# Pass-table arithmetic moved from the vector engine to GpSimd, and the slot computation moved behind the first transposition

A Trainium2 kernel in raw Bass, reviewed for correctness before it was run.

## The reference

~~~python
import math
import jax, jax.numpy as jnp
from jax import lax
import numpy as np
D_MODEL = 1024
BATCH = 1
SEQ = 1024
DEPTH = 1
CHUNK = 64
MIX_WIDTH = D_MODEL
ATTN_WIDTH = MIX_WIDTH // 2
SSM_WIDTH = MIX_WIDTH - ATTN_WIDTH
HEAD_DIM = 64
N_HEADS = ATTN_WIDTH // HEAD_DIM
Q_BLOCK = 128
SSM_GROUP = 16
N_SSM_GROUPS = SSM_WIDTH // SSM_GROUP
SSM_STATE = 64
DT_MIN = 1e-3
DT_MAX = 1e-1
IN_WIDTH = 3 * ATTN_WIDTH + N_HEADS + SSM_WIDTH
N_EXPERTS = 32
TOP_K = 4
D_FF = D_MODEL
SWIGLU_LIMIT = 7.0
SWIGLU_ALPHA = 1.702
MOE_BLOCK = 128
PLE_DIM = 256
NORM_EPS = 1e-5
kernel_name = "hymba_s5_fox_moe_ple_encoder"
def rmsnorm(x, g):
    xf = x.astype(jnp.float32)
    y = xf * lax.rsqrt(jnp.mean(xf * xf, axis=-1, keepdims=True) + NORM_EPS)
    return (y * g.astype(jnp.float32)).astype(x.dtype)
def forgetting_attention(q, k, v, log_f):
    b, s, h, dh = q.shape
    n_blk = s // Q_BLOCK
    c_t = jnp.cumsum(log_f, axis=1).transpose(0, 2, 1)
    c_blocks = c_t.reshape(b, h, n_blk, Q_BLOCK).transpose(2, 0, 1, 3)
    q_blocks = q.reshape(b, n_blk, Q_BLOCK, h, dh).transpose(1, 0, 2, 3, 4)
    key_pos = jnp.arange(s)
    scale = dh ** -0.5
    def one_block(args):
        i, q_i, c_i = args
        q_pos = i * Q_BLOCK + jnp.arange(Q_BLOCK)
        logits = jnp.einsum('bqhd,bkhd->bhqk', q_i, k,
                            preferred_element_type=jnp.float32) * scale
        logits = logits + c_i[..., :, None] - c_t[..., None, :]
        logits = jnp.where(key_pos[None, :] <= q_pos[:, None], logits, -jnp.inf)
        w = jax.nn.softmax(logits, axis=-1)
        return jnp.einsum('bhqk,bkhd->bqhd', w.astype(v.dtype), v)
    out = lax.map(one_block, (jnp.arange(n_blk), q_blocks, c_blocks))
    return out.transpose(1, 0, 2, 3, 4).reshape(b, s, h, dh)
def s5_mixer(u, lam_re, lam_im, log_dt, b_re, b_im, c_re, c_im, d_skip, w_glu, b_glu):
    bsz, s, _ = u.shape
    f32 = jnp.float32
    uf = u.astype(f32).reshape(bsz, s, N_SSM_GROUPS, SSM_GROUP)
    dt = jnp.exp(log_dt.astype(f32))[:, None]
    lr = lam_re.astype(f32)
    li = lam_im.astype(f32)
    mag = jnp.exp(lr * dt)
    ab_re = mag * jnp.cos(li * dt)
    ab_im = mag * jnp.sin(li * dt)
    den = lr * lr + li * li
    nr = ab_re - 1.0
    z_re = (nr * lr + ab_im * li) / den
    z_im = (ab_im * lr - nr * li) / den
    br = b_re.astype(f32)
    bi = b_im.astype(f32)
    bb_re = z_re[..., None] * br - z_im[..., None] * bi
    bb_im = z_re[..., None] * bi + z_im[..., None] * br
    bu_re = jnp.einsum('bsgc,gpc->bsgp', uf, bb_re)
    bu_im = jnp.einsum('bsgc,gpc->bsgp', uf, bb_im)
    a_re = jnp.broadcast_to(ab_re, (1, s) + ab_re.shape)
    a_im = jnp.broadcast_to(ab_im, (1, s) + ab_im.shape)
    def combine(e1, e2):
        a1r, a1i, b1r, b1i = e1
        a2r, a2i, b2r, b2i = e2
        return (a2r * a1r - a2i * a1i,
                a2r * a1i + a2i * a1r,
                a2r * b1r - a2i * b1i + b2r,
                a2r * b1i + a2i * b1r + b2i)
    _, _, x_re, x_im = lax.associative_scan(combine, (a_re, a_im, bu_re, bu_im), axis=1)
    y = (jnp.einsum('bsgp,gcp->bsgc', x_re, c_re.astype(f32))
         - jnp.einsum('bsgp,gcp->bsgc', x_im, c_im.astype(f32)))
    y = y.reshape(bsz, s, SSM_WIDTH) + d_skip.astype(f32) * u.astype(f32)
    g = jax.nn.gelu(y)
    out = g * jax.nn.sigmoid(g @ w_glu.astype(f32) + b_glu.astype(f32))
    return out.astype(u.dtype)
def clamped_swiglu(gu):
    gate = jnp.minimum(gu[:, :D_FF], SWIGLU_LIMIT)
    up = jnp.clip(gu[:, D_FF:], -SWIGLU_LIMIT, SWIGLU_LIMIT)
    return gate * jax.nn.sigmoid(SWIGLU_ALPHA * gate) * (up + 1.0)
def moe_ffn(h, w_router, b_router, w_gu, b_gu, w_dn, b_dn):
    t, d = h.shape
    logits = (h @ w_router + b_router).astype(jnp.float32)
    top_val, top_idx = lax.top_k(logits, TOP_K)
    gates = jax.nn.softmax(top_val, axis=-1)
    n_assign = t * TOP_K
    flat_e = top_idx.reshape(-1)
    flat_tok = jnp.broadcast_to(jnp.arange(t, dtype=jnp.int32)[:, None], (t, TOP_K)).reshape(-1)
    flat_g = gates.reshape(-1)
    order = jnp.argsort(flat_e)
    se = flat_e[order]
    stok = flat_tok[order]
    sg = flat_g[order]
    counts = jnp.bincount(flat_e, length=N_EXPERTS)
    starts = jnp.cumsum(counts) - counts
    padded = (counts + MOE_BLOCK - 1) // MOE_BLOCK * MOE_BLOCK
    pad_end = jnp.cumsum(padded)
    pad_start = pad_end - padded
    dest = pad_start[se] + jnp.arange(n_assign) - starts[se]
    cap = n_assign + N_EXPERTS * MOE_BLOCK
    n_blocks = cap // MOE_BLOCK
    row_tok = jnp.full((cap,), t, dtype=jnp.int32).at[dest].set(stok)
    row_gate = jnp.zeros((cap,), jnp.float32).at[dest].set(sg)
    blk_expert = jnp.minimum(
        jnp.searchsorted(pad_end, jnp.arange(n_blocks) * MOE_BLOCK, side='right'),
        N_EXPERTS - 1)
    h_pad = jnp.concatenate([h, jnp.zeros((1, d), h.dtype)], axis=0)
    def expert_block(args):
        e, toks = args
        xb = h_pad[toks]
        act = clamped_swiglu(xb @ w_gu[e] + b_gu[e])
        return act @ w_dn[e] + b_dn[e]
    y = lax.map(expert_block, (blk_expert, row_tok.reshape(n_blocks, MOE_BLOCK)))
    y = y.reshape(cap, d) * row_gate[:, None].astype(y.dtype)
    return jnp.zeros((t + 1, d), y.dtype).at[row_tok].add(y)[:t]
def setup_inputs(seed: int = 0) -> dict:
    key = jax.random.key(seed)
    ks = jax.random.split(key, 32)
    f32 = jnp.float32
    nrm = lambda k, shape, scale: jax.random.normal(k, shape, f32) * scale
    G, P, C = N_SSM_GROUPS, SSM_STATE, SSM_GROUP
    x = nrm(ks[0], (BATCH, SEQ, D_MODEL), 1.0)
    p = nrm(ks[1], (DEPTH, BATCH, SEQ, PLE_DIM), 1.0)
    norm_mix_g = 1.0 + nrm(ks[2], (DEPTH, D_MODEL), 0.02)
    w_in = nrm(ks[3], (DEPTH, D_MODEL, IN_WIDTH), D_MODEL ** -0.5)
    b_f = jnp.linspace(1.0, 6.0, N_HEADS, dtype=f32)[None, :] + nrm(ks[4], (DEPTH, N_HEADS), 0.1)
    lam_re = -0.5 + nrm(ks[5], (DEPTH, G, P), 0.01)
    lam_im = jnp.broadcast_to(math.pi * jnp.arange(P, dtype=f32), (DEPTH, G, P)) + nrm(ks[6], (DEPTH, G, P), 0.01)
    log_dt = jax.random.uniform(ks[7], (DEPTH, G), f32, math.log(DT_MIN), math.log(DT_MAX))
    b_re = nrm(ks[8], (DEPTH, G, P, C), (2 * C) ** -0.5)
    b_im = nrm(ks[9], (DEPTH, G, P, C), (2 * C) ** -0.5)
    c_re = nrm(ks[10], (DEPTH, G, C, P), (2 * P) ** -0.5)
    c_im = nrm(ks[11], (DEPTH, G, C, P), (2 * P) ** -0.5)
    d_skip = nrm(ks[12], (DEPTH, SSM_WIDTH), 1.0)
    w_glu = nrm(ks[13], (DEPTH, SSM_WIDTH, SSM_WIDTH), SSM_WIDTH ** -0.5)
    b_glu = nrm(ks[14], (DEPTH, SSM_WIDTH), 0.01)
    attn_out_g = 1.0 + nrm(ks[15], (DEPTH, ATTN_WIDTH), 0.02)
    ssm_out_g = 1.0 + nrm(ks[16], (DEPTH, SSM_WIDTH), 0.02)
    w_out = nrm(ks[17], (DEPTH, MIX_WIDTH, D_MODEL), MIX_WIDTH ** -0.5)
    norm_ffn_g = 1.0 + nrm(ks[18], (DEPTH, D_MODEL), 0.02)
    w_router = nrm(ks[19], (DEPTH, D_MODEL, N_EXPERTS), D_MODEL ** -0.5)
    b_router = nrm(ks[20], (DEPTH, N_EXPERTS), 0.01)
    w_gu = nrm(ks[21], (DEPTH, N_EXPERTS, D_MODEL, 2 * D_FF), D_MODEL ** -0.5)
    b_gu = nrm(ks[22], (DEPTH, N_EXPERTS, 2 * D_FF), 0.01)
    w_dn = nrm(ks[23], (DEPTH, N_EXPERTS, D_FF, D_MODEL), D_FF ** -0.5)
    b_dn = nrm(ks[24], (DEPTH, N_EXPERTS, D_MODEL), 0.01)
    norm_ple_g = 1.0 + nrm(ks[25], (DEPTH, D_MODEL), 0.02)
    w_ple_gate = nrm(ks[26], (DEPTH, D_MODEL, D_MODEL), D_MODEL ** -0.5)
    w_ple_proj = nrm(ks[27], (DEPTH, PLE_DIM, D_MODEL), PLE_DIM ** -0.5)
    norm_final_g = 1.0 + nrm(ks[28], (D_MODEL,), 0.02)
    return {"x": x, "p": p, "norm_mix_g": norm_mix_g, "w_in": w_in, "b_f": b_f,
            "lam_re": lam_re, "lam_im": lam_im, "log_dt": log_dt,
            "b_re": b_re, "b_im": b_im, "c_re": c_re, "c_im": c_im,
            "d_skip": d_skip, "w_glu": w_glu, "b_glu": b_glu,
            "attn_out_g": attn_out_g, "ssm_out_g": ssm_out_g, "w_out": w_out,
            "norm_ffn_g": norm_ffn_g, "w_router": w_router, "b_router": b_router,
            "w_gu": w_gu, "b_gu": b_gu, "w_dn": w_dn, "b_dn": b_dn,
            "norm_ple_g": norm_ple_g, "w_ple_gate": w_ple_gate, "w_ple_proj": w_ple_proj,
            "norm_final_g": norm_final_g}
def reference(x, p, norm_mix_g, w_in, b_f, lam_re, lam_im, log_dt, b_re, b_im, c_re, c_im,
              d_skip, w_glu, b_glu, attn_out_g, ssm_out_g, w_out, norm_ffn_g,
              w_router, b_router, w_gu, b_gu, w_dn, b_dn,
              norm_ple_g, w_ple_gate, w_ple_proj, norm_final_g):
    bsz, s, d = x.shape
    split_at = [ATTN_WIDTH, 2 * ATTN_WIDTH, 3 * ATTN_WIDTH, 3 * ATTN_WIDTH + N_HEADS]
    for i in range(DEPTH):
        h = rmsnorm(x, norm_mix_g[i])
        proj = h @ w_in[i]
        q, k, v, f_logit, u = jnp.split(proj, split_at, axis=-1)
        q = q.reshape(bsz, s, N_HEADS, HEAD_DIM)
        k = k.reshape(bsz, s, N_HEADS, HEAD_DIM)
        v = v.reshape(bsz, s, N_HEADS, HEAD_DIM)
        log_f = jax.nn.log_sigmoid(f_logit.astype(jnp.float32) + b_f[i].astype(jnp.float32))
        attn = forgetting_attention(q, k, v, log_f).reshape(bsz, s, ATTN_WIDTH)
        ssm = s5_mixer(u, lam_re[i], lam_im[i], log_dt[i], b_re[i], b_im[i], c_re[i], c_im[i],
                       d_skip[i], w_glu[i], b_glu[i])
        mixed = jnp.concatenate([rmsnorm(attn, attn_out_g[i]), rmsnorm(ssm, ssm_out_g[i])], axis=-1)
        x = x + mixed @ w_out[i]
        h = rmsnorm(x, norm_ffn_g[i]).reshape(bsz * s, d)
        x = x + moe_ffn(h, w_router[i], b_router[i], w_gu[i], b_gu[i], w_dn[i], b_dn[i]).reshape(bsz, s, d)
        gate = jax.nn.sigmoid(rmsnorm(x, norm_ple_g[i]) @ w_ple_gate[i])
        x = x + gate * (p[i] @ w_ple_proj[i])
    return rmsnorm(x, norm_final_g)
_drawn_inputs = setup_inputs
def setup_inputs(seed=0):
    import zlib
    import numpy as np
    out = dict(_drawn_inputs(seed))
    spreads = {}
    factors = {'lam_re': 64.0,
     'b_glu': 6.499,
     'b_gu': 8.0,
     'b_dn': 8.0,
     'norm_ple_g': 50.784,
     'norm_final_g': 7.464,
     'b_re': 2.867,
     'c_im': 2.769}
    for name, (base, spread) in spreads.items():
        noise = np.random.default_rng([zlib.crc32(name.encode()), seed]).standard_normal(out[name].shape)
        drawn = base * np.exp(spread * noise) if base else spread * noise
        out[name] = __import__('jax').numpy.asarray(drawn.astype(out[name].dtype))
    for name, factor in factors.items():
        out[name] = (out[name] * factor).astype(out[name].dtype)
    return out
~~~

## The kernel before

This version passed the check below.

Parts that the change does not touch are left out, as marked.

~~~python
from contextlib import ExitStack
import math
import numpy as np
import concourse.bass as bass
from concourse import mybir
ALU = mybir.AluOpType
ACT = mybir.ActivationFunctionType
F32 = mybir.dt.float32
BF16 = mybir.dt.bfloat16
I32 = mybir.dt.int32
U32 = mybir.dt.uint32
AX_X = mybir.AxisListType.X
P = 128
D = 1024
T = 1024
KT = D // P
HEADS, DH = 8, 64
QT = T // P
CH = 8
NCH = T // CH
SSW = 512
SC = 16
NG = SSW // SC
GP = NG // 2
NB = 4
GB = GP // NB
E = 32
TOPK = 4
W = 256
FT = 8
WIDTHS = (96, 112, 120, 128, 144, 192, 224, 256)
GR = 32
ND = 4
DQ = D // ND
NGR = WIDTHS[0] // GR
NU = 2 * NGR
NW = len(WIDTHS)
MAXPASS = E + T * TOPK // W + NW - 1
ROWS = T * TOPK
EPS = 1e-5
FAR = 1e30
O_GMIX, O_GSSM, O_BGLU = 0, 8, 12
O_LR, O_LI, O_LDT = 16, 32, 48
O_BR, O_BI, O_CR, O_CI = 64, 320, 576, 832
O_GATT = 1088
O_GFFN = 1092
N_SMALL = 1100
O_ID, O_TRI, O_IOTA, O_PIDX, O_TID, O_QD, O_MA = 0, 128, 256, 384, 385, 393, 394
N_CONST = 522
PROJ = ([("u", t) for t in range(8)] + [("v", t) for t in range(8)] + [("f", n) for n in range(2)]
        + [("k", m, n) for m in range(4) for n in range(2)] + [("q", m, n) for m in range(4) for n in range(2)])
PIECES = [(k, b) for b in range(NB) for k in ("prep", "state", "out")]
PIECE_AFTER = {}
OUT_BANK = [0] * (NB - 1) + [6]
# ... lines 55 to 60 left out
WO_BANK = [0, 2, 4] + [2 * (w % 2) for w in range(3, 16)]
TILES = [(p, i) for p in range(HEADS // 2) for i in (0, 7, 1, 6, 2, 5, 3, 4)]
NT = len(TILES)
AHEAD = 3
UNITS = [sum(1 + (i >= 4) for _, i in TILES[:s]) for s in range(NT + 1)]
def turn_groups(i):
    return [(0, 0), (1, 0)] if i < 4 else [(0, 0), (0, 1), (1, 1), (1, 0)]
def build(nc, x_cm, x_tm, pT, small, consts, b_f, d_skipT, b_router, gains, w_in, w_glu, w_out,
          w_router, w_router_q, w_gu, w_dn, b_exp, b_gu, b_dn, w_ple_gate, w_ple_proj, out, hs, ys, cum):
    with ExitStack() as ctx:
        sem = {}
        def S(name):
            if name not in sem:
                sem[name] = ctx.enter_context(nc.semaphore(name))
            return sem[name]
        base = (nc.sbuf_base + 127) // 128 * 128
        R_Q = base
        R_H = R_Q + 32768
        R_K = R_H + 32768
        R_V = R_K + 32768
        R_PT = R_V + 16640
        R_U = R_PT + 18432
        R_S = R_U + 16384
        R_C = R_S + 48640
# ... lines 85 to 92 left out
        ps = ctx.enter_context(nc.psum_tensor("ps", [P, 8, 512], F32))
# ... lines 94 to 96 left out
        tri = cst[:, O_TRI:O_TRI + P]
        iota32 = cst[:, O_IOTA:O_IOTA + 32]
        iota = cst[:, O_IOTA:O_IOTA + P]
        pidx = cst[:, O_PIDX:O_PIDX + 1]
        tid = cst[:, O_TID:O_TID + 8]
        quad = cst[:, O_QD:O_QD + 1]
# ... lines 103 to 115 left out
        gates = sb("gates", [P, 8, TOPK])
        slots = sb("slots", [P, 8 * TOPK], U32)
        rowc = sb("rowc", [P, 4, 2], U32)
        first = sb("first", [1, 1], I32)
# ... lines 120 to 144 left out
        kA = at("kA", [P, HEADS // 2, T], F32, R_K)
        vA = at("vA", [P, QT, 512], F32, R_V)
        cumb = at("cumb", [P, 2, 2, T], F32, R_K + 16384)
        sc01 = at("sc01", [P, 2, 2, T], F32, R_Q)
# ... lines 149 to 187 left out
        rss = at("rss", [P, 16], F32, R_S + 47104)
        wout = at("wout", [P, KT, D], F32, R_V)
        x1 = at("x1", [P, 8, D], F32, R_Q)
        hn = at("hn", [P, 8, D], F32, R_S + 8192)
# ... lines 192 to 202 left out
        sm4 = at("sm4", [P, 8], F32, o); o += 32
        oh = at("oh", [P, 8, TOPK, 32], F32, o); o += 4096
        sel = at("sel", [P, 8, 32], F32, o); o += 1024
        prf = at("prf", [P, 8, 32], F32, o); o += 1024
        smap = at("smap", [P, 8, 32], F32, o); o += 1024
        rt = at("rt", [P, 16, 32], F32, o); o += 2048
        tabf = at("tabf", [P, 4], F32, o); o += 32
        psf = at("psf", [P, 32], F32, o); o += 128
        psi = at("psi", [P, 3, 32], I32, o); o += 384
        pcr = at("pcr", [P, 2, 32], F32, o); o += 256
        cmask = at("cmask", [P, NW, 33], F32, o); o += 1056
        cnum = at("cnum", [P, NW, 33], F32, o); o += 1056
        cend = at("cend", [P, NW, 33], F32, o); o += 1056
        ctot = at("ctot", [P, NW], F32, o); o += 32
        cwid = at("cwid", [P, NW, 33], F32, R_S + 46080)
        crow = at("crow", [P, NW, 33], F32, R_S + 47136)
        cown = at("cown", [P, NW, 33], F32, R_S + 24768)
        cbase = at("cbase", [P, NW, 33], F32, R_S + 25824)
        assert NW * 33 * 4 <= 1056
        slf = at("slf", [P, 32], F32, o); o += 128
        fold = at("fold", [P, 3, 32], F32, R_S + 48192)
        ssq = at("ssq", [P, 1], F32, R_S + 48576)
        sqd = at("sqd", [P, 2, 512], F32, R_H + 24576)
        csel = at("csel", [P, 9, 32], F32, R_V + 32768)
        before = at("before", [1, 32], F32, R_V + 33920)
        lgp = at("lgp", [P, 2, P], F32, R_V + 34048)
        assert o <= R_S
        o = R_V
        ohc = at("ohc", [P, 32, 2 * MAXPASS + 4], F32, o); o += 128 * (2 * MAXPASS + 4)
        ohr = at("ohr", [P, 32, P], F32, o); o += 16384
        ohp = at("ohp", [P, 8, TOPK, 32], F32, o); o += 4096
        smp = at("smp", [P, 8, 32], F32, R_S + 45056)
        assert o <= R_U
        wg = at("wg", [P, FT, KT, 2, P], F32, R_H)
        wd = at("wd", [P, 2, FT, 512], F32, R_H + 65536)
        o = R_U
        actT = at("actT", [P, FT, W], F32, o); o += 8192
        gb = at("gb", [P, 2, W], F32, o); o += 2048
        ub = at("ub", [P, 2, W], F32, o); o += 2048
        sg = at("sg", [P, 2, W], F32, o); o += 2048
        tb = at("tb", [P, 2, W], F32, o); o += 2048
        xg = at("xg", [P, 2, D], F32, o); o += 8192
        xT = at("xT", [P, KT, W], F32, o); o += 8192
        yb = at("yb", [P, 2, D], F32, o); o += 8192
        bin_ = at("bin_", [P, 16], F32, o); o += 64
# ... lines 248 to 276 left out
        def _(sp):
# ... lines 278 to 297 left out
            def cum_rows(p):
                sp.dma_start(cumb[:, p % 2, :, :], cum[2 * p:2 * p + 2, :].unsqueeze(0).to_broadcast([P, 2, T])).then_inc(S(f"cb_ld{p % 2}"), 16)
            cum_rows(0)
            toeplitz(2)
# ... lines 302 to 335 left out
            sp.wait_ge(S("rt_evac"), 8)
            sp.wait_ge(S("first_ready"), 1)
            e0 = sp.value_load(first[0:1, 0:1], min_val=0, max_val=E - 1)
            for f in range(4):
# ... lines 340 to 342 left out
            sp.wait_ge(S("tab_ld"), 16)
            npass = sp.value_load(passrow[0:1, 4 * NW - 1:4 * NW], min_val=T * TOPK // W, max_val=MAXPASS)
            def wait_at(name, value):
                sp.wait_ge(S(name), value)
                sp.sem_inc(S("passed"), 1)
            def table(b):
                e = sp.value_load(passrow[0:1, bass.ds(4 * b, 1)], min_val=0, max_val=E - 1)
# ... lines 350 to 381 left out
        def _(pool):
# ... lines 383 to 406 left out
            def bc(a, n):
                return a.unsqueeze(2).to_broadcast([P, GB, n, SC])
            def bt(a, n):
                return a.unsqueeze(3).to_broadcast([P, GB, n, SC])
            pool.wait_ge(S("coef_ready"), 1)
            for b in range(NB):
# ... lines 413 to 425 left out
                for k in range(7):
# ... lines 427 to 432 left out
                    link(g.tensor_tensor(q2, phi_i[:, :, 0:n], si, ALU.mult))
                    link(g.tensor_tensor(phi_r[:, :, n:2 * n], q1, q2, ALU.subtract))
                    g.tensor_tensor(q1, phi_r[:, :, 0:n], si, ALU.mult)
                    link(g.tensor_tensor(q2, phi_i[:, :, 0:n], sr, ALU.mult))
# ... lines 437 to 488 left out
                for a_ in range(2):
                    rows = scores_of(s)[:, a_, 0:(i + 1) * P]
                    g.tensor_scalar(rows, rows, rden[:, s % 4, a_:a_ + 1], 1.0, ALU.mult, ALU.mult).then_inc(S("pn_ready"), 1)
                if s % 2 == 0 and s < 16:
                    gelu_in(s // 2)
                if 17 <= s < 25:
                    gelu_out(s - 17)
                if s >= 11 and s % 8 == 3:
                    head_squares(s // 8 - 1)
            head_squares(3)
            def gather(half, rows, groups=4):
                for r in range(groups):
                    g.indirect_dma_start(xg[:, half, DQ * r:DQ * r + DQ], None, hs[:, :], bass.IndirectOffsetOnAxis(ap=rows[:, r, half:half + 1], axis=0)
                                         ).then_inc(S(f"rows{half}_ld"), 16)
            def bias_rows(e):
                for j in range(2):
                    pool.dma_start(bb[GR * j:GR * j + GR, :, :, :], b_gu[bass.ds(e, 1), :, :, j, :].to_broadcast([GR, 2, 2, 256])).then_inc(S("bb_ld"), 16)
            pool.wait_ge(S("x1_ready"), 8)
            link(g.tensor_tensor(hn[:, 7, :], x1[:, 7, :], gffn[:, :], ALU.mult))
            pool.wait_ge(S("rt_evac"), 8)
            g.tensor_scalar(hn[:, 7, :], hn[:, 7, :], rstd[:, 7:8], 1.0, ALU.mult, ALU.mult).then_inc(S("hn_ready"), 1)
            pool.wait_ge(S("hs_st"), 16 * 8)
            pool.wait_ge(S("first_ready"), 1)
            e0 = pool.value_load(first[0:1, 0:1], min_val=0, max_val=E - 1)
            pool.wait_ge(S("cnt_mm"), 4)
            bias_rows(e0)
            pool.dma_start(xg[96:P, 0, 3 * DQ:3 * DQ + 32], b_router[96:P, :]).then_inc(S("rows0_ld"), 16)
            pool.wait_ge(S("rowid_ready"), 2)
            gather(0, rowq, NGR)
            pool.dma_start(bin_[:, :], b_exp[bass.ds(e0, 1)].rearrange("o p c -> (o p) c")).then_inc(S("be_ld"), 16)
            pool.sem_inc(S("y_free"), 1)
            pool.wait_ge(S("tab_ld"), 16)
            npass = pool.value_load(passrow[0:1, 4 * NW - 1:4 * NW], min_val=T * TOPK // W, max_val=MAXPASS)
            def wait_at(name, value):
                pool.wait_ge(S(name), value)
                pool.sem_inc(S("passed"), 1)
            def gather_pass(b, ahead):
                n_then = pool.value_load(passrow[0:1, bass.ds(4 * b + 4 * ahead + 2, 1)], min_val=0, max_val=W)
                wait_at("xt_evac", b + ahead)
                g.tensor_copy(rowc[:, :, :], rowq[:, :, bass.ds(2 * b + 2 * ahead, 2)]).then_inc(S("rowc_ready"), 1)
                wait_at("rowc_ready", b + ahead)
                gather(0, rowc)
                with pool.If(n_then > P):
                    gather(1, rowc)
# ... lines 533 to 537 left out
            def serve_pass(b, narrow):
# ... lines 539 to 560 left out
                pool.wait_ge(S("y_st"), b * 64 + 64)
                pool.sem_inc(S("y_free"), 1)
            with pool.Fori(0, ends0) as b:
                serve_pass(b, True)
# ... lines 565 to 569 left out
            wait_at("rows1_ld", npass * 64 + 64)
            pool.wait_ge(S("slots_ready"), 1)
            for t in range(8):
                if t >= 2:
                    pool.wait_ge(S("x2_ready"), t - 1)
                for k in range(TOPK):
                    g.indirect_dma_start(yg[:, t % 2, k, :], None, ys[0:ROWS, :],
                                         bass.IndirectOffsetOnAxis(ap=slots[:, t * TOPK + k:t * TOPK + k + 1], axis=0)
                                         ).then_inc(S(f"yg_ld{t % 2}"), 16)
        @block.scalar
        def _(act):
# ... lines 581 to 694 left out
            a.activation(ssum[:, 7:8], ssum[:, 7:8], ACT.Sqrt).then_inc(S("row_sd"), 1)
            a.activation(selq[:, :, :, :], ident.rearrange("p (r j) -> p r j", r=4).unsqueeze(2).to_broadcast([P, 4, ND, 32]), ACT.Copy).then_inc(S("selq_ready"), 1)
            act.wait_ge(S("top_ready"), 1)
            a.activation(ex4[:, :, :], ex4[:, :, :], ACT.Exp).then_inc(S("ge_ready"), 1)
            act.wait_ge(S("cnt_mm"), 2)
            a.activation(smap[:, :, :].rearrange("p t e -> p (t e)"), ps[:, 0, 0:256], ACT.Copy).then_inc(S("rank_ready"), 1)
            act.wait_ge(S("rt_evac"), 9)
            act.wait_ge(S("hs_st"), 16 * 6)
            def gates_in(half, part):
                t = 4 * half + part
                for k in range(TOPK):
                    ins = a.activation(gsp[:, k, t, :], oh[:, t, k, :], ACT.Copy, scale=gates[:, t, k:k + 1])
                if part == 3:
                    ins.then_inc(S("gs_ready"), 1)
            def gates_turned(half):
                act.wait_ge(S("cnt_mm"), 3 + half)
# ... lines 711 to 754 left out
            act.wait_ge(S("gu_evac"), 2)
            act.sem_inc(S("y_evac"), 1)
            ends = [act.value_load(passrow[0:1, 4 * c + 3:4 * c + 4], min_val=c + 1, max_val=MAXPASS) for c in range(NW)]
            def y_narrow(b):
                act.wait_ge(S("y_free"), b + 1)
# ... lines 760 to 824 left out
        def _(dve):
# ... lines 826 to 833 left out
            C = lambda i: cf[:, i, :]
            tt = lambda o_, a_, b_, op: link(v.tensor_tensor(o_, a_, b_, op))
            def angles():
                dve.wait_ge(S("angle_step"), 1)
# ... lines 838 to 844 left out
                for dst, turn in ((4, 0.0), (5, 0.25)):
# ... lines 846 to 850 left out
                    link(v.tensor_scalar(C(10), C(10), turn * two_pi, 3.1415925, ALU.add, ALU.min))
                    ins = v.tensor_scalar(C(dst), C(10), -3.1415925, None, ALU.max)
                    if dst == 5:
                        ins.then_inc(S("angle_step"), 1)
                    else:
                        link(ins)
            def cmul(o_r, o_i, a_r, a_i, b_r, b_i, x, y):
                v.tensor_tensor(x, a_r, b_r, ALU.mult)
                link(v.tensor_tensor(y, a_i, b_i, ALU.mult))
                link(v.tensor_tensor(o_r, x, y, ALU.subtract))
                v.tensor_tensor(x, a_r, b_i, ALU.mult)
                link(v.tensor_tensor(y, a_i, b_r, ALU.mult))
# ... lines 863 to 867 left out
            def coefficients():
# ... lines 869 to 872 left out
                v.memset(pw_i[:, :, 0:1], 0.0)
                v.tensor_scalar(C(9), pw_r[:, :, 1], -1.0, None, ALU.add)
                v.tensor_tensor(C(10), lr, lr, ALU.mult)
                link(v.tensor_tensor(C(11), li, li, ALU.mult))
# ... lines 877 to 882 left out
                link(v.tensor_tensor(C(14), C(9), li, ALU.mult))
                tt(C(13), C(13), C(14), ALU.subtract)
                v.tensor_tensor(C(11), C(11), C(10), ALU.mult)
                link(v.tensor_tensor(C(13), C(13), C(10), ALU.mult))
                zr = C(11).unsqueeze(2).to_broadcast([P, GP, SC])
                zi = C(13).unsqueeze(2).to_broadcast([P, GP, SC])
                T1 = t1[:, 0:256].rearrange("p (g c) -> p g c", c=SC)
                T2 = t2[:, 0:256].rearrange("p (g c) -> p g c", c=SC)
# ... lines 891 to 895 left out
                link(v.tensor_tensor(T4, zi, br_, ALU.mult))
                v.tensor_tensor(br_, T1, T2, ALU.subtract)
                link(v.tensor_tensor(bi_, T3, T4, ALU.add))
                pr, pi = pw_r, pw_i
                x = lambda n: t1[:, 0:GP * n].rearrange("p (g n) -> p g n", n=n)
                y = lambda n: t2[:, 0:GP * n].rearrange("p (g n) -> p g n", n=n)
                for lo, n in ((1, 1), (2, 2), (4, 4)):
                    sr = pr[:, :, lo:lo + 1].to_broadcast([P, GP, n])
# ... lines 904 to 919 left out
            def batch_coef(b):
                gs = slice(GB * b, GB * b + GB)
                if b:
                    dve.wait_ge(S("sy_mm"), b)
                bc = lambda z, n: z.unsqueeze(2).to_broadcast([P, GB, n, SC])
                bt = lambda z, n: z.unsqueeze(3).to_broadcast([P, GB, n, SC])
                x = t1[:, :].rearrange("p (g t c) -> p g t c", g=GB, c=SC)
                y = t2[:, :].rearrange("p (g t c) -> p g t c", g=GB, c=SC)
                v.tensor_tensor(x, bc(cr_[:, gs], CH + 1), bt(pw_r[:, gs], CH + 1), ALU.mult)
                link(v.tensor_tensor(y, bc(ci_[:, gs], CH + 1), bt(pw_i[:, gs], CH + 1), ALU.mult))
                link(v.tensor_tensor(ca_r[:, :, :, :], x, y, ALU.subtract))
                x = t1[:, 0:512].rearrange("p (g t c) -> p g t c", g=GB, c=SC)
                y = t2[:, 0:512].rearrange("p (g t c) -> p g t c", g=GB, c=SC)
                v.tensor_tensor(x, bt(pv_r[:, gs], CH), bc(br_[:, gs], CH), ALU.mult)
                link(v.tensor_tensor(y, bt(pv_i[:, gs], CH), bc(bi_[:, gs], CH), ALU.mult))
                v.tensor_tensor(ba_r[:, :, :, :], x, y, ALU.subtract).then_inc(S("coef_r"), 1)
                link(v.tensor_copy(r8t[:, :, 1:NCH], cf[:, 3, gs].unsqueeze(2).to_broadcast([P, GB, NCH - 1])))
            def batch_scan(b):
                x = t1[:, 0:512].rearrange("p (g j) -> p g j", g=GB)
# ... lines 939 to 947 left out
                link(v.tensor_tensor(y, zr, phi_i[:, :, :], ALU.mult))
                link(v.tensor_tensor(v_i[:, :, :], x, y, ALU.subtract))
                fl = lambda z: z[:, :, :].rearrange("p g j -> p (g j)")
                v.tensor_tensor_scan(t1[:, 0:512], fl(r8t), fl(v_r), 0.0, ALU.mult, ALU.add)
                ins = v.tensor_tensor_scan(t2[:, 0:512], fl(r8t), fl(v_i), 0.0, ALU.mult, ALU.add)
                ins.then_inc(S("scan_done"), 1)
                dve.wait_ge(S("scan_done"), b + 1)
                v.tensor_tensor(v_r[:, :, :], phi_r[:, :, :], x, ALU.mult)
                link(v.tensor_tensor(v_i[:, :, :], phi_i[:, :, :], y, ALU.mult))
                v.tensor_tensor(xs_r[:, :, 1:NCH], v_r[:, :, 0:NCH - 1], v_i[:, :, 0:NCH - 1], ALU.subtract).then_inc(S("xr_ready"), 1)
            dve.wait_ge(S("aux_ld"), 16)
            for k in range(KT):
                dve.wait_ge(S("sq_ready"), k + 1)
                v.tensor_scalar(hT[:, k, :], hT[:, k, :], par[:, O_GMIX + k:O_GMIX + k + 1], None, ALU.mult).then_inc(S("h_ready"), 1)
                if k >= 2:
                    dve.wait_ge(S("sq_added"), k - 1)
# ... lines 964 to 982 left out
            for i, un in enumerate(PROJ):
                bank = 2 + i % 4
                if un[0] == "f":
# ... lines 986 to 995 left out
                    link(v.tensor_tensor(zh, zh, rbr[0:8, 512 * un[1]:512 * un[1] + 512], ALU.mult))
                    v.tensor_scalar(zh, zh, bf[:, 0:1], None, ALU.add).then_inc(S("pj_evac"), 1)
                    if un[1] == 1:
                        dve.wait_ge(S("pj_evac"), i + 1)
                        v.scalar_tensor_tensor(azf[:, :], zf[:, :], -1.0, zf[:, :], ALU.mult, ALU.max).then_inc(S("lf_in"), 1)
                        dve.wait_ge(S("lf_out"), 1)
                        link(v.scalar_tensor_tensor(azf[:, :], zf[:, :], 0.0, azf[:, :], ALU.min, ALU.subtract))
                        v.tensor_tensor_scan(zf[:, :], one8[:, :], azf[:, :], 0.0, ALU.mult, ALU.add).then_inc(S("cum_ready"), 1)
                if un[0] in "kq":
# ... lines 1005 to 1112 left out
            def logits(t):
# ... lines 1114 to 1122 left out
                link(v.tensor_copy(ix, i8[:, t, 0:TOPK]))
                link(v.tensor_tensor(oh[:, t, :, :], ix.unsqueeze(2).to_broadcast([P, TOPK, 32]),
                                     iota32.unsqueeze(1).to_broadcast([P, TOPK, 32]), ALU.is_equal))
                v.tensor_reduce(sel[:, t, :], oh[:, t, :, :].rearrange("p k e -> p e k"), AX_X, ALU.add).then_inc(S("sel_ready"), 1)
                if t == 7:
                    v.tensor_tensor(ex4[:, :, :], m8[:, :, 0:TOPK], m8[:, :, 0:1].to_broadcast([P, 8, TOPK]), ALU.subtract).then_inc(S("top_ready"), 1)
                dve.wait_ge(S("sel_ready"), t + 1)
                v.tensor_tensor(csel[:, t + 1, :], csel[:, t, :], sel[:, t, :], ALU.add).then_inc(S("cs_ready"), 1)
# ... lines 1131 to 1136 left out
            def router_turn(t):
# ... lines 1138 to 1140 left out
                turn_32(v, h2T[:, t % 2, :, :], hq[:, t % 2, :]).then_inc(S("ht_evac"), 1)
            link(v.tensor_reduce(fold[:, 0, :], ident.rearrange("p (j e) -> p e j", j=4), AX_X, ALU.add))
            link(v.tensor_copy(fold[:, 1:3, :], fold[:, 0:1, :].to_broadcast([P, 2, 32])))
            link(v.tensor_tensor(wr[:, :, :], wr[:, :, :], par[:, O_GFFN:O_GFFN + KT].unsqueeze(2).to_broadcast([P, KT, 32]), ALU.mult))
            for t in range(7):
                resid(t, 0)
# ... lines 1147 to 1169 left out
            for i, w in enumerate(WIDTHS):
                v.memset(cwid[:, i, :], float(w))
            link(v.memset(crow[:, :, 32:33], 0.0))
            dve.wait_ge(S("ge_ready"), 1)
            link(v.tensor_reduce(sm4[:, :], ex4[:, :, :], AX_X, ALU.add))
            link(v.reciprocal(sm4[:, :], sm4[:, :]))
            v.tensor_tensor(gates[:, :, :], ex4[:, :, :], sm4[:, :].unsqueeze(2).to_broadcast([P, 8, TOPK]), ALU.mult).then_inc(S("rt_evac"), 1)
            dve.wait_ge(S("cnt_mm"), 1)
            R = lambda i: rt[:, i, :]
            RW = R(5 + NW)
            tot = ps[:, 1, 352:384]
            v.tensor_copy(R(0), tot)
            link(v.tensor_scalar(R(2), tot, 0.0, None, ALU.is_gt))
            for i in range(1, T // W):
                link(v.scalar_tensor_tensor(R(2), R(0), float(W * i), R(2), ALU.is_gt, ALU.add))
            for i, w in enumerate(WIDTHS[:-1]):
                ins = v.scalar_tensor_tensor(R(5 + i), R(2), float(w), R(0), ALU.mult, ALU.is_lt)
            link(ins)
            link(v.tensor_scalar(RW, R(5), float(WIDTHS[1] - WIDTHS[0]), float(WIDTHS[0]), ALU.mult, ALU.add))
            for i in range(1, NW - 1):
                link(v.scalar_tensor_tensor(RW, R(5 + i), float(WIDTHS[i + 1] - WIDTHS[i]), RW, ALU.mult, ALU.add))
            v.tensor_scalar(cmask[:, 0, 0:32], R(5), -1.0, 1.0, ALU.mult, ALU.add)
            for i in range(1, NW - 1):
                v.tensor_tensor(cmask[:, i, 0:32], R(4 + i), R(5 + i), ALU.subtract)
            link(v.tensor_copy(cmask[:, NW - 1, 0:32], R(3 + NW)))
            v.tensor_tensor(crow[:, :, 0:32], cmask[:, :, 0:32], R(0).unsqueeze(1).to_broadcast([P, NW, 32]), ALU.mult)
            link(v.tensor_tensor(cnum[:, :, 0:32], cmask[:, :, 0:32], R(2).unsqueeze(1).to_broadcast([P, NW, 32]), ALU.mult))
            link(v.tensor_reduce(ctot[:, :], cnum[:, :, 0:32], AX_X, ALU.add))
            link(v.tensor_scalar(cnum[:, :, 32], ctot[:, :], 0.0, None, ALU.is_equal))
            fl = lambda z: z[:, :, :].rearrange("p c e -> p (c e)")
            one = ones[:, 0:1].to_broadcast([P, NW * 33])
            link(v.tensor_tensor_scan(fl(cend), one, fl(cnum), 0.0, ALU.mult, ALU.add))
            v.tensor_scalar(before[:, 0:31], cend[0:1, 0, 0:31], 0.0, None, ALU.is_le)
            link(v.tensor_tensor(cnum[:, :, :], cend[:, :, :], cnum[:, :, :], ALU.subtract))
            v.tensor_reduce(before[:, 31:32], before[:, 0:31], AX_X, ALU.add)
            dve.wait_ge(S("hs_st"), 16 * 6)
            link(v.tensor_tensor(cbase[:, :, 0:32], cmask[:, :, 0:32], cnum[:, :, 0:32], ALU.mult))
            v.tensor_copy(first[:, :], before[:, 31:32]).then_inc(S("first_ready"), 1)
            link(v.tensor_reduce(R(4), cbase[:, :, 0:32].rearrange("p c e -> p e c"), AX_X, ALU.add))
            sw = RW.unsqueeze(1).to_broadcast([P, 8, 32])
            dve.wait_ge(S("rank_ready"), 1)
            link(v.scalar_tensor_tensor(prf[:, :, :], sw, 1.0, smap[:, :, :], ALU.mult, ALU.is_le))
            for i in range(2, T // W):
                link(v.scalar_tensor_tensor(smp[:, :, :], sw, float(i), smap[:, :, :], ALU.mult, ALU.is_le))
                link(v.tensor_tensor(prf[:, :, :], prf[:, :, :], smp[:, :, :], ALU.add))
            link(v.tensor_scalar(R(1), RW, -1.0, float(W), ALU.mult, ALU.add))
            link(v.tensor_tensor(prf[:, :, :], prf[:, :, :], R(1).unsqueeze(1).to_broadcast([P, 8, 32]), ALU.mult))
            link(v.tensor_tensor(prf[:, :, :], smap[:, :, :], prf[:, :, :], ALU.add))
            link(v.scalar_tensor_tensor(smp[:, :, :], R(4).unsqueeze(1).to_broadcast([P, 8, 32]), float(W), prf[:, :, :], ALU.mult, ALU.add))
            link(v.tensor_tensor(ohp[:, :, :, :], oh[:, :, :, :], smp[:, :, :].unsqueeze(2).to_broadcast([P, 8, TOPK, 32]), ALU.mult))
            link(v.tensor_reduce(psf[:, :], ohp[:, :, :, :].rearrange("p t k e -> p (t k) e"), AX_X, ALU.add))
            link(v.tensor_copy(psi[:, 0, :], psf[:, :]))
            v.tensor_scalar(psi[:, 1, :], psi[:, 0, :], 7, None, ALU.logical_shift_right)
            link(v.tensor_scalar(psi[:, 2, :], psi[:, 0, :], P - 1, None, ALU.bitwise_and))
            link(v.tensor_copy(pcr[:, :, :], psi[:, 1:3, :]))
            nh = 2 * MAXPASS + 4
            for q in range(4):
                c = slice(8 * q, 8 * q + 8)
                v.tensor_tensor(ohr[:, c, :], pcr[:, 1, c].unsqueeze(2).to_broadcast([P, 8, P]), iota.unsqueeze(1).to_broadcast([P, 8, P]), ALU.is_equal)
                v.tensor_tensor(ohc[:, c, :], pcr[:, 0, c].unsqueeze(2).to_broadcast([P, 8, nh]),
                                     iota[:, 0:nh].unsqueeze(1).to_broadcast([P, 8, nh]), ALU.is_equal).then_inc(S("hot_ready"), 1)
            link(v.tensor_tensor_scan(fl(cbase), one, fl(crow), 0.0, ALU.mult, ALU.add))
            v.tensor_tensor(cbase[:, :, :], cbase[:, :, :], crow[:, :, :], ALU.subtract)
            v.tensor_scalar(ctot[:, :], iota[:, 0:NW], pidx, None, ALU.is_equal)
            link(v.tensor_scalar(cown[:, :, :], cnum[:, :, :], pidx, None, ALU.is_le))
            link(v.scalar_tensor_tensor(cown[:, :, :], cend[:, :, :], pidx, cown[:, :, :], ALU.is_gt, ALU.mult))
            v.tensor_tensor(ctot[:, :], ctot[:, :], cend[:, :, 32], ALU.mult)
            link(v.scalar_tensor_tensor(cnum[:, :, :], cnum[:, :, :], pidx, cwid[:, :, :], ALU.subtract, ALU.mult))
            v.tensor_tensor(cwid[:, :, :], cwid[:, :, :], cown[:, :, :], ALU.mult)
            v.tensor_tensor(cend[:, :, :], cbase[:, :, :], cnum[:, :, :], ALU.subtract)
            link(v.tensor_tensor(cnum[:, :, :], crow[:, :, :], cnum[:, :, :], ALU.add))
            v.tensor_tensor(cend[:, :, :], cend[:, :, :], cown[:, :, :], ALU.mult)
            link(v.tensor_tensor(cnum[:, :, :], cnum[:, :, :], cown[:, :, :], ALU.mult))
            v.memset(cown[:, :, 32:33], 0.0)
            link(v.tensor_tensor(cown[:, :, 0:32], cown[:, :, 0:32], iota32.unsqueeze(1).to_broadcast([P, NW, 32]), ALU.mult))
            v.tensor_reduce(tabf[:, 0:1], fl(cown), AX_X, ALU.add)
            v.tensor_reduce(tabf[:, 1:2], fl(cend), AX_X, ALU.add)
            v.tensor_reduce(tabf[:, 2:3], fl(cnum), AX_X, ALU.add)
            v.tensor_reduce(tabf[:, 3:4], ctot[:, :], AX_X, ALU.add)
            link(v.tensor_reduce(R(6 + NW)[:, 0:1], fl(cwid), AX_X, ALU.add))
            link(v.tensor_tensor(tabf[:, 2:3], tabf[:, 2:3], R(6 + NW)[:, 0:1], ALU.min))
            v.tensor_copy(passtab[:, :], tabf[:, :]).then_inc(S("tab_ready"), 1)
            dve.wait_ge(S("id_mm"), 1)
            v.tensor_copy(rowid[:, :], ps[:, 1, P - nh:P]).then_inc(S("rowid_ready"), 1)
            dve.wait_ge(S("id_mm"), 2)
            v.tensor_scalar(rowq[:, :, :], ps[:, 6, 0:4 * nh].rearrange("p (r n) -> p r n", n=nh), float(ND), quad, ALU.mult, ALU.add).then_inc(S("rowid_ready"), 1)
            dve.wait_ge(S("hs_st"), 16 * 8)
            link(v.memset(xg[:, 1, :], 0.0))
            v.memset(yb[:, 1, :], 0.0).then_inc(S("gu_evac"), 2)
            link(v.tensor_tensor(cmask[:, :, 0:32], cmask[:, :, 0:32], cbase[:, :, 0:32], ALU.mult))
            link(v.tensor_reduce(R(1), cmask[:, :, 0:32].rearrange("p c e -> p e c"), AX_X, ALU.add))
            link(v.tensor_tensor(smap[:, :, :], smap[:, :, :], R(1).unsqueeze(1).to_broadcast([P, 8, 32]), ALU.add))
            dve.wait_ge(S("gs_ready"), 2)
            link(v.tensor_tensor(oh[:, :, :, :], oh[:, :, :, :], smap[:, :, :].unsqueeze(2).to_broadcast([P, 8, TOPK, 32]), ALU.mult))
            link(v.tensor_reduce(slf[:, :], oh[:, :, :, :].rearrange("p t k e -> p (t k) e"), AX_X, ALU.add))
            v.tensor_copy(slots[:, :], slf[:, :]).then_inc(S("slots_ready"), 1)
            dve.wait_ge(S("slots_ready"), 1)
            dve.wait_ge(S("tab_ld"), 16)
            npass = dve.value_load(passrow[0:1, 4 * NW - 1:4 * NW], min_val=T * TOPK // W, max_val=MAXPASS)
            ends0 = dve.value_load(passrow[0:1, 3:4], min_val=1, max_val=MAXPASS)
            def turn_in(half):
                return v.transpose(xT[:, :, P * half:P * half + P].rearrange("p c (r j) -> p r c j", r=4),
                                   xg[:, half, :].rearrange("p (r c i) -> p r c i", r=4, i=32))
            dve.wait_ge(S("rows0_ld"), 64)
            v.transpose(xT[:, :, 0:GR * NGR].rearrange("p c (r j) -> p r c j", r=NGR),
                        xg[:, 0, 0:DQ * NGR].rearrange("p (r c i) -> p r c i", r=NGR, i=32)).then_inc(S("xt_evac"), 1)
            with dve.Fori(0, ends0) as b:
                dve.wait_ge(S("be_ld"), b * 16 + 16)
                dve.wait_ge(S("bb_ld"), b * 32 + 32)
                for ut in range(NU):
                    h, s, last = ut // NGR, ut % 2, ut == NU - 1
                    step = 3 if last else 1
                    done = b * FT + (FT if last else ut + 1)
                    dve.wait_ge(S("bu_mm"), b * NU + ut + 1)
                    if ut >= 3:
                        dve.wait_ge(S("at_turn"), b * NU + ut - 2)
                    v.tensor_tensor(gb[0:64, s, :], ps[0:64, s, 0:256], bb[:, 0, h, :], ALU.add)
                    v.tensor_tensor(ub[0:64, s, :], ps[64:128, s, 0:256], bb[:, 1, h, :], ALU.add).then_inc(S("gu_evac"), step)
                    dve.wait_ge(S("gu_evac"), done + 2)
                    v.tensor_scalar(gb[0:64, s, :], gb[0:64, s, :], 7.0, None, ALU.min).then_inc(S("g_ready"), step)
                    ins = v.tensor_scalar(ub[0:64, s, :], ub[0:64, s, :], 7.0, -7.0, ALU.min, ALU.max)
                    if last:
                        ins.then_inc(S("be_used"), 1)
                    dve.wait_ge(S("sig_ready"), b * FT + ut + 1)
                    v.tensor_tensor(tb[0:64, s, :], gb[0:64, s, :], sg[0:64, s, :], ALU.mult).then_inc(S("tb_ready"), step)
                    dve.wait_ge(S("tb_ready"), done)
                    v.scalar_tensor_tensor(actB[:, ut % 3, :], ub[0:64, s, :], 1.0, tb[0:64, s, :], ALU.add, ALU.mult).then_inc(S("act_ready"), step)
                dve.wait_ge(S("rows0_ld"), b * 64 + 128)
                turn_in(0).then_inc(S("xt_evac"), 1)
            with dve.Fori(ends0, npass) as b:
                dve.wait_ge(S("be_ld"), b * 16 + 16)
                v.tensor_copy(bcur[:, 0:8], bin_[:, 0:8])
                v.tensor_scalar(bcur[:, 8:16], bin_[:, 8:16], 1.0, None, ALU.add).then_inc(S("be_used"), 1)
                dve.wait_ge(S("be_used"), b + 1)
                def glu_out(f):
# ... lines 1305 to 1373 left out
        def _(pe):
# ... lines 1375 to 1627 left out
            def gates_turn(half):
                pe.wait_ge(S("gs_ready"), half + 1)
                for k in range(TOPK):
                    ins = m.matmul(ps[:, 7, half * P:half * P + P], gsp[:, k, 4 * half:4 * half + 4, :].rearrange("p t e -> p (t e)"), ident,
# ... lines 1632 to 1674 left out
            pe.wait_ge(S("tab_ld"), 16)
            ends = [pe.value_load(passrow[0:1, 4 * c + 3:4 * c + 4], min_val=c + 1, max_val=MAXPASS) for c in range(NW)]
            npass = ends[NW - 1]
            def expert_pass(b, w):
                pe.wait_ge(S("xt_evac"), b + 1)
# ... lines 1680 to 1728 left out
            def narrow_pass(b):
# ... lines 1730 to 1746 left out
                def turn_act(ut):
                    pe.wait_ge(S("act_ready"), b * FT + ut + 1)
                    if ut >= 2:
                        pe.wait_ge(S("ab_evac"), b * NU + ut - 1)
                    pe.sem_inc(S("passed"), 1)
                    ins = m.transpose(ps[:, 4 + ut % 2, 0:64], actB[:, ut % 3, 0:P], ident[0:64, 0:64])
                    if ut == NU - 2:
# ... lines 1754 to 1827 left out
def kernel(x, p, norm_mix_g, w_in, b_f, lam_re, lam_im, log_dt, b_re, b_im, c_re, c_im, d_skip, w_glu, b_glu,
# ... lines 1829 to 1832 left out
    A = np.asarray
# ... lines 1834 to 1871 left out
    for name, a in ins.items():
        arrays[f"in_{name}"] = cont(a)
        aps.append(nc.dram_tensor(f"in_{name}", a.shape, mybir.dt.from_np(a.dtype), kind="ExternalInput").ap())
    out = nc.dram_tensor("out", (P, 8, D), F32, kind="ExternalOutput").ap()
    hs = nc.dram_tensor("normalised_rows", (ND * T, DQ), F32).ap()
    ys = nc.dram_tensor("expert_rows", (ROWS + W, D), F32).ap()
    cum = nc.dram_tensor("gate_sums", (HEADS, T), F32).ap()
# ... lines 1879 to 1882 left out
~~~

## The change

The change shortens the vector engine's serial stretch between routing and the first expert pass. The class scan is issued early, and GpSimd then builds the ownership, base and end tables from `cbase`, `cnum`, `cend`, `crow` and `cwid` while the vector engine builds the one-hot row maps. GpSimd gets a scratch tile `cin`, because the fused compare-and-multiply becomes two instructions. The output-slot computation is not needed until the end, so it moves behind the first `xT` transposition and lets the first pass start sooner.

~~~diff
--- before.py
+++ after.py
@@ -222,8 +222,9 @@
         slf = at("slf", [P, 32], F32, o); o += 128
         fold = at("fold", [P, 3, 32], F32, R_S + 48192)
         ssq = at("ssq", [P, 1], F32, R_S + 48576)
         sqd = at("sqd", [P, 2, 512], F32, R_H + 24576)
+        cin = at("cin", [P, NW, 33], F32, R_V + 31008)
         csel = at("csel", [P, 9, 32], F32, R_V + 32768)
         before = at("before", [1, 32], F32, R_V + 33920)
         lgp = at("lgp", [P, 2, P], F32, R_V + 34048)
         assert o <= R_S
@@ -506,10 +507,27 @@
             pool.wait_ge(S("x1_ready"), 8)
             link(g.tensor_tensor(hn[:, 7, :], x1[:, 7, :], gffn[:, :], ALU.mult))
             pool.wait_ge(S("rt_evac"), 8)
             g.tensor_scalar(hn[:, 7, :], hn[:, 7, :], rstd[:, 7:8], 1.0, ALU.mult, ALU.mult).then_inc(S("hn_ready"), 1)
+            pool.wait_ge(S("first_ready"), 2)
+            pl = lambda z: z[:, :, :].rearrange("p c e -> p (c e)")
+            g.tensor_tensor(cbase[:, :, :], cbase[:, :, :], crow[:, :, :], ALU.subtract)
+            g.tensor_scalar(ctot[:, :], iota[:, 0:NW], pidx, 1.0, ALU.is_equal, ALU.mult)
+            g.tensor_scalar(cown[:, :, :], cnum[:, :, :], pidx, 1.0, ALU.is_le, ALU.mult)
+            link(g.tensor_scalar(cin[:, :, :], cend[:, :, :], pidx, 1.0, ALU.is_gt, ALU.mult))
+            g.tensor_tensor(ctot[:, :], ctot[:, :], cend[:, :, 32], ALU.mult)
+            g.tensor_tensor(cown[:, :, :], cown[:, :, :], cin[:, :, :], ALU.mult)
+            link(g.tensor_scalar(cnum[:, :, :], cnum[:, :, :], pidx, 1.0, ALU.subtract, ALU.mult))
+            link(g.tensor_tensor(cnum[:, :, :], cnum[:, :, :], cwid[:, :, :], ALU.mult))
+            g.tensor_tensor(cwid[:, :, :], cwid[:, :, :], cown[:, :, :], ALU.mult)
+            g.tensor_tensor(cend[:, :, :], cbase[:, :, :], cnum[:, :, :], ALU.subtract)
+            link(g.tensor_tensor(cnum[:, :, :], crow[:, :, :], cnum[:, :, :], ALU.add))
+            g.tensor_tensor(cend[:, :, :], cend[:, :, :], cown[:, :, :], ALU.mult)
+            link(g.tensor_tensor(cnum[:, :, :], cnum[:, :, :], cown[:, :, :], ALU.mult))
+            g.memset(cown[:, :, 32:33], 0.0)
+            link(g.tensor_tensor(cown[:, :, 0:32], cown[:, :, 0:32], iota32.unsqueeze(1).to_broadcast([P, NW, 32]), ALU.mult))
+            pool.sem_inc(S("tabs_ready"), 1)
             pool.wait_ge(S("hs_st"), 16 * 8)
-            pool.wait_ge(S("first_ready"), 1)
             e0 = pool.value_load(first[0:1, 0:1], min_val=0, max_val=E - 1)
             pool.wait_ge(S("cnt_mm"), 4)
             bias_rows(e0)
             pool.dma_start(xg[96:P, 0, 3 * DQ:3 * DQ + 32], b_router[96:P, :]).then_inc(S("rows0_ld"), 16)
@@ -1205,8 +1223,9 @@
             dve.wait_ge(S("hs_st"), 16 * 6)
             link(v.tensor_tensor(cbase[:, :, 0:32], cmask[:, :, 0:32], cnum[:, :, 0:32], ALU.mult))
             v.tensor_copy(first[:, :], before[:, 31:32]).then_inc(S("first_ready"), 1)
             link(v.tensor_reduce(R(4), cbase[:, :, 0:32].rearrange("p c e -> p e c"), AX_X, ALU.add))
+            v.tensor_tensor_scan(fl(cbase), one, fl(crow), 0.0, ALU.mult, ALU.add).then_inc(S("first_ready"), 1)
             sw = RW.unsqueeze(1).to_broadcast([P, 8, 32])
             dve.wait_ge(S("rank_ready"), 1)
             link(v.scalar_tensor_tensor(prf[:, :, :], sw, 1.0, smap[:, :, :], ALU.mult, ALU.is_le))
             for i in range(2, T // W):
@@ -1227,22 +1246,9 @@
                 c = slice(8 * q, 8 * q + 8)
                 v.tensor_tensor(ohr[:, c, :], pcr[:, 1, c].unsqueeze(2).to_broadcast([P, 8, P]), iota.unsqueeze(1).to_broadcast([P, 8, P]), ALU.is_equal)
                 v.tensor_tensor(ohc[:, c, :], pcr[:, 0, c].unsqueeze(2).to_broadcast([P, 8, nh]),
                                      iota[:, 0:nh].unsqueeze(1).to_broadcast([P, 8, nh]), ALU.is_equal).then_inc(S("hot_ready"), 1)
-            link(v.tensor_tensor_scan(fl(cbase), one, fl(crow), 0.0, ALU.mult, ALU.add))
-            v.tensor_tensor(cbase[:, :, :], cbase[:, :, :], crow[:, :, :], ALU.subtract)
-            v.tensor_scalar(ctot[:, :], iota[:, 0:NW], pidx, None, ALU.is_equal)
-            link(v.tensor_scalar(cown[:, :, :], cnum[:, :, :], pidx, None, ALU.is_le))
-            link(v.scalar_tensor_tensor(cown[:, :, :], cend[:, :, :], pidx, cown[:, :, :], ALU.is_gt, ALU.mult))
-            v.tensor_tensor(ctot[:, :], ctot[:, :], cend[:, :, 32], ALU.mult)
-            link(v.scalar_tensor_tensor(cnum[:, :, :], cnum[:, :, :], pidx, cwid[:, :, :], ALU.subtract, ALU.mult))
-            v.tensor_tensor(cwid[:, :, :], cwid[:, :, :], cown[:, :, :], ALU.mult)
-            v.tensor_tensor(cend[:, :, :], cbase[:, :, :], cnum[:, :, :], ALU.subtract)
-            link(v.tensor_tensor(cnum[:, :, :], crow[:, :, :], cnum[:, :, :], ALU.add))
-            v.tensor_tensor(cend[:, :, :], cend[:, :, :], cown[:, :, :], ALU.mult)
-            link(v.tensor_tensor(cnum[:, :, :], cnum[:, :, :], cown[:, :, :], ALU.mult))
-            v.memset(cown[:, :, 32:33], 0.0)
-            link(v.tensor_tensor(cown[:, :, 0:32], cown[:, :, 0:32], iota32.unsqueeze(1).to_broadcast([P, NW, 32]), ALU.mult))
+            dve.wait_ge(S("tabs_ready"), 1)
             v.tensor_reduce(tabf[:, 0:1], fl(cown), AX_X, ALU.add)
             v.tensor_reduce(tabf[:, 1:2], fl(cend), AX_X, ALU.add)
             v.tensor_reduce(tabf[:, 2:3], fl(cnum), AX_X, ALU.add)
             v.tensor_reduce(tabf[:, 3:4], ctot[:, :], AX_X, ALU.add)
@@ -1255,16 +1261,8 @@
             v.tensor_scalar(rowq[:, :, :], ps[:, 6, 0:4 * nh].rearrange("p (r n) -> p r n", n=nh), float(ND), quad, ALU.mult, ALU.add).then_inc(S("rowid_ready"), 1)
             dve.wait_ge(S("hs_st"), 16 * 8)
             link(v.memset(xg[:, 1, :], 0.0))
             v.memset(yb[:, 1, :], 0.0).then_inc(S("gu_evac"), 2)
-            link(v.tensor_tensor(cmask[:, :, 0:32], cmask[:, :, 0:32], cbase[:, :, 0:32], ALU.mult))
-            link(v.tensor_reduce(R(1), cmask[:, :, 0:32].rearrange("p c e -> p e c"), AX_X, ALU.add))
-            link(v.tensor_tensor(smap[:, :, :], smap[:, :, :], R(1).unsqueeze(1).to_broadcast([P, 8, 32]), ALU.add))
-            dve.wait_ge(S("gs_ready"), 2)
-            link(v.tensor_tensor(oh[:, :, :, :], oh[:, :, :, :], smap[:, :, :].unsqueeze(2).to_broadcast([P, 8, TOPK, 32]), ALU.mult))
-            link(v.tensor_reduce(slf[:, :], oh[:, :, :, :].rearrange("p t k e -> p (t k) e"), AX_X, ALU.add))
-            v.tensor_copy(slots[:, :], slf[:, :]).then_inc(S("slots_ready"), 1)
-            dve.wait_ge(S("slots_ready"), 1)
             dve.wait_ge(S("tab_ld"), 16)
             npass = dve.value_load(passrow[0:1, 4 * NW - 1:4 * NW], min_val=T * TOPK // W, max_val=MAXPASS)
             ends0 = dve.value_load(passrow[0:1, 3:4], min_val=1, max_val=MAXPASS)
             def turn_in(half):
@@ -1272,8 +1270,16 @@
                                    xg[:, half, :].rearrange("p (r c i) -> p r c i", r=4, i=32))
             dve.wait_ge(S("rows0_ld"), 64)
             v.transpose(xT[:, :, 0:GR * NGR].rearrange("p c (r j) -> p r c j", r=NGR),
                         xg[:, 0, 0:DQ * NGR].rearrange("p (r c i) -> p r c i", r=NGR, i=32)).then_inc(S("xt_evac"), 1)
+            link(v.tensor_tensor(cmask[:, :, 0:32], cmask[:, :, 0:32], cbase[:, :, 0:32], ALU.mult))
+            link(v.tensor_reduce(R(1), cmask[:, :, 0:32].rearrange("p c e -> p e c"), AX_X, ALU.add))
+            link(v.tensor_tensor(smap[:, :, :], smap[:, :, :], R(1).unsqueeze(1).to_broadcast([P, 8, 32]), ALU.add))
+            dve.wait_ge(S("gs_ready"), 2)
+            link(v.tensor_tensor(oh[:, :, :, :], oh[:, :, :, :], smap[:, :, :].unsqueeze(2).to_broadcast([P, 8, TOPK, 32]), ALU.mult))
+            link(v.tensor_reduce(slf[:, :], oh[:, :, :, :].rearrange("p t k e -> p (t k) e"), AX_X, ALU.add))
+            v.tensor_copy(slots[:, :], slf[:, :]).then_inc(S("slots_ready"), 1)
+            dve.wait_ge(S("slots_ready"), 1)
             with dve.Fori(0, ends0) as b:
                 dve.wait_ge(S("be_ld"), b * 16 + 16)
                 dve.wait_ge(S("bb_ld"), b * 32 + 32)
                 for ut in range(NU):
~~~

## The check

The check is the build for the chip, then a run in the instruction-level simulator with its race detector on. The run must end, and the outputs must be finite and agree with the reference within bounds. The ways it can end:

A. it passes
B. a data race: two accesses to the same memory (SBUF, PSUM or DRAM) that nothing orders, a PSUM bank conflict among them
C. a semaphore race: a wait that different increments can meet, or an increment or clear that is not ordered with a wait and can change what the wait sees
D. deadlock or hang: instructions wait on each other for ever, whether the build finds the cycle, the simulator stops, or the run times out
E. NaN or inf turns up in an output or on the way
F. wrong values: finite, but they differ from the reference by more than the check allows
G. a read of memory that was never written or still holds another tile's data, or an access out of bounds
H. the build refuses the kernel: no space, an operand or instruction that the hardware rules do not allow, or a check of the builder such as low-precision accumulation
I. the chip stops the program with an error

## The review, before the run

**Scratch placement (least trusted).** `cin` is a new tile of `NW*33*4` = 1056 bytes at `R_V + 31008`, so it covers offsets 31008 to 32064 from `R_V`.

The neighbouring layout starts at `o = R_V`:
- `MAXPASS` = 32 + 16 + 7 = 55, so `ohc` takes 128 * 114 = 14592 bytes.
- `ohr` takes 16384 bytes and ends at 30976.
- `ohp` takes the next 4096 bytes, 30976 to 35072. That is exactly `R_U`, since 16640 + 18432 = 35072.

The whole of `cin` therefore lies inside `ohp`.

Older tiles there, `csel` and `before` among them, also alias `ohp`. They belong to earlier steps: `before` is copied into `first` before the vector engine writes `ohp`. `cin` is live on another engine during the same phase.

**Who orders `cin` and `ohp`.** GpSimd passes `pool.wait_ge(S("first_ready"), 2)`. It issues three instructions, writes `cin`, and reads it in `g.tensor_tensor(cown, cown, cin, ALU.mult)`.

The increment that releases it is on the early scan. The vector engine then goes on through `rank_ready`, `prf`, `smp` and `link(v.tensor_tensor(ohp[...], oh[...], ...))`, and reads `ohp` back into `psf`. Its first wait on this GpSimd work is `dve.wait_ge(S("tabs_ready"), 1)`, after all four `hot_ready` increments.

`rank_ready` comes from the scalar engine after `cnt_mm` 2 and carries nothing from this GpSimd chain. `link` orders only its own engine. So the `cin` write and read are unordered against the `ohp` write and read.

About nine linked vector instructions stand between the scan and the `ohp` write, against three GpSimd instructions before `cin`. GpSimd may well be finished with `cin` first, and the values could come out right. That is timing, not a semaphore edge, and a race detector should reject it. In the old version the vector engine did both jobs in program order with no `cin`.

**Other table buffers.** `cbase` is scanned after the linked `R(4)` reduction that reads it. `cend`, `cnum`, `crow` and `cwid` were finished earlier on the vector engine, so `first_ready` 2 covers them. `cown` and `cbase` lie in `hn` row 4; the vector engine waited for `hs_st` 96 before that increment, so GpSimd inherits the order. `cmask` stays on the vector engine. Safe.

**GpSimd chain.** Each step that reads an earlier result follows a `link`, and unlinked instructions are followed by a linked one on the same in-order engine. All operations stay within a partition, so the Q7 cores exchange nothing. `tabs_ready` is incremented after the last `link`, so a sequencer increment is sound there. No operand is in PSUM.

**Semaphore counts.** `first_ready` gets two increments, both from the vector engine in order. SP needs 1 and GpSimd needs 2. `tabs_ready` gets one increment and one wait.

**Deadlock.** GpSimd releases `hn_ready` for row 7 before the new wait. The vector engine needs only `hs_st` 96 (six stores) before both `first_ready` increments. The table chain needs nothing later from the vector engine. No cycle.

**Moved slot code.** `cbase` is already reduced by `crow` through `tabs_ready`. `gs_ready` 2 still guards overwriting `oh`. The serving buffers `gb`, `ub` and `tb` may alias routing scratch, but the vector engine writes them after the slot code. `sg` follows `g_ready`, which also comes later. The early `xt_evac` lets PE start and lets GpSimd refill `xg`, which begins at `R_S`, above the routing scratch that `assert o <= R_S` bounds. `slots_ready` still precedes the final gathers.

**Numerics and build.** Splitting the fused comparison into two 0/1 masks and a product gives the same values. The extra `1.0, ALU.mult` is neutral and matches the two-operation form GpSimd already uses. `cin` is fully written before it is read.

Chances: A 5%, B 86%, C 1%, D 1%, E 1%, F 3%, G 1%, H 1%, I 1%.

Forecast: B

## The result

The version failed with a data race.

~~~text
RaceCondition: Single-core race (core 0)
WRITE(ohp_175) without proper synchronization with prior op READ(cin_169) which is Pool instruction #401, but this WRITE is only synchronized with Pool instructions through #393.
Prior Instruction I-1253 :  PL TensorTensor out=[dt.float32@cown_163_set:[[264, 128], [1, 264]]] in=[dt.float32@cown_163_set:[[264, 128], [1, 264]], dt.float32@cin_169_set:[[264, 128], [1, 264]]] op=AluOpType.mult 
Current Instruction I-4459 : DVE TensorTensor wait:S[dve_chain]>=219 out=[dt.float32@ohp_175_set:[[1024, 128], [1, 1024]]] in=[dt.float32@oh_148_set:[[1024, 128], [1, 1024]], dt.float32@smp_176_set:[[256, 128], [32, 8], [0, 4], [1, 32]]] op=AluOpType.mult  update:S[dve_chain]++1
~~~

## The repair

A later version passed the same check. Against the failing version:

~~~diff
--- before.py
+++ after.py
@@ -217,19 +217,19 @@
         cwid = at("cwid", [P, NW, 33], F32, R_S + 46080)
         crow = at("crow", [P, NW, 33], F32, R_S + 47136)
         cown = at("cown", [P, NW, 33], F32, R_S + 24768)
         cbase = at("cbase", [P, NW, 33], F32, R_S + 25824)
         assert NW * 33 * 4 <= 1056
         slf = at("slf", [P, 32], F32, o); o += 128
         fold = at("fold", [P, 3, 32], F32, R_S + 48192)
         ssq = at("ssq", [P, 1], F32, R_S + 48576)
         sqd = at("sqd", [P, 2, 512], F32, R_H + 24576)
-        cin = at("cin", [P, NW, 33], F32, R_V + 31008)
+        cin = at("cin", [P, NW, 33], F32, R_S + 20480)
         csel = at("csel", [P, 9, 32], F32, R_V + 32768)
         before = at("before", [1, 32], F32, R_V + 33920)
         lgp = at("lgp", [P, 2, P], F32, R_V + 34048)
         assert o <= R_S
         o = R_V
         ohc = at("ohc", [P, 32, 2 * MAXPASS + 4], F32, o); o += 128 * (2 * MAXPASS + 4)
         ohr = at("ohr", [P, 32, P], F32, o); o += 16384
         ohp = at("ohp", [P, 8, TOPK, 32], F32, o); o += 4096
         smp = at("smp", [P, 8, 32], F32, R_S + 45056)
~~~

## Why

**The fault.** The change places the new GpSimd scratch tile inside memory that the vector engine uses for `ohp` in the same phase, and no semaphore orders the two.

The line at fault is `cin = at("cin", [P, NW, 33], F32, R_V + 31008)`. It covers 8 * 33 * 4 = 1056 bytes per partition, offsets 31008 to 32064 from `R_V`. `ohp` follows `ohc` and `ohr` from `o = R_V`. With `MAXPASS` = 55 these take 14592 and 16384 bytes, so `ohp` covers 30976 to 35072, and all of `cin` lies inside it.

**The order of events.**
- The vector engine issues the early scan of `cbase` with the second `first_ready` increment, then continues without waiting for GpSimd.
- GpSimd passes `pool.wait_ge(S("first_ready"), 2)`, writes `cin`, and reads it in `g.tensor_tensor(cown[:, :, :], cown[:, :, :], cin[:, :, :], ALU.mult)`.
- The vector engine reaches `link(v.tensor_tensor(ohp[:, :, :, :], ...` as its tenth instruction after the scan. It waits for this GpSimd work only later, at `dve.wait_ge(S("tabs_ready"), 1)`, after the one-hot maps.

`first_ready` carries order from the vector engine to GpSimd. Nothing carries it back before `ohp` is written.

This is the pair the tool names. The write of `ohp` is the vector instruction whose only wait is `S[dve_chain]>=219`, its own chain. The prior operation is GpSimd's multiply of `cown` by `cin`, Pool instruction #401. The vector engine is known to follow Pool only through #393.

**The repair.** It is one line, with nothing unrelated in it: `cin` moves to `R_S + 20480`, covering `R_S` offsets 20480 to 21536. Among the printed tiles it now meets two others, and both have an order:
- **Before it, `hn` row 3.** `hn` starts at `R_S + 8192` with 4096 bytes per row, so row 3 is 20480 to 24576. The vector engine passes `dve.wait_ge(S("hs_st"), 16 * 6)` before both `first_ready` increments, so GpSimd inherits that wait. `cown`, in row 4, relied on it already. That the six stores include row 3 is in lines left out, but the later version passed.
- **After it, `yb`.** It starts at `R_S + 16384`, so `yb[:, 1, :]` starts exactly at 20480. Its printed writer at this stage is `v.memset(yb[:, 1, :], 0.0)`, which follows the `tabs_ready` wait in the vector engine's program. GpSimd raises `tabs_ready` after a `link` that comes later than the read of `cin`.

`cin` also stays clear of `cown`, at 24768.

This cures the fault rather than silencing the check, because the two accesses no longer share bytes. The engines can still overlap as before. Waiting on `tabs_ready` before the write of `ohp` would also give an order, but it would put the vector engine behind GpSimd's chain (not run).

**Not settled.** The message names one pair. GpSimd's write of `cin` against the vector engine's use of `ohp` looks equally unordered, but no run reports it. Which earlier semaphore accounts for #393 is not shown, and neither are the values the failing version would have produced.

## On a chip

It could do harm: a late GpSimd would multiply `cown` by `ohp` products and spoil the pass table, or write masks over `ohp` before it is reduced and spoil the row positions. The architecture overview in the Trainium skill says that engines run in parallel, meet only through semaphores, and that unsynchronised access to the same memory is a real hazard. GpSimd has only three instructions before its `cin` write and the vector engine nine before `ohp`, so the right order may often occur, but no chip run is shown.

## The review in hindsight

The forecast was right, and for the reason the tool reported. The deciding step was summing the layout from `o = R_V`, which put `cin` at 31008 inside `ohp` at 30976 to 35072. Next came asking which wait leads from GpSimd back to the vector engine. The answer was `dve.wait_ge(S("tabs_ready"), 1)`, which stands after `ohp` has been written and read.

The review also did not let the likely timing count as safety: "That is timing, not a semaphore edge". The tool names this pair, the write of `ohp` against the read of `cin`. The places it judged safe, including the counts of `first_ready` and `tabs_ready` and the moved slot code, agree with a passing version that changes only the address of `cin`.

## What to carry to other kernels

When work moves to another engine and gains a scratch tile at a hand-chosen address, compute the tile's byte range and list every tile over those bytes that is live until the two engines meet again. Space that was safe for program-ordered tiles on one engine need not be safe for a tile used by another. A semaphore that starts the second engine orders nothing in the other direction, so the next writer of the scratch bytes must come after the completion wait; the repair here chose space whose next printed writer does.
